# A change to a kernel

A Trainium2 kernel in raw Bass. Each change is traced through the code before it is run; then its result is given, and at the end why.

## The inputs

From the reference program:

~~~python
D_MODEL = 2048
BATCH = 1
SEQ = 256
DEPTH = 1
HEAD_DIM = 128
N_SB_HEADS = 8
N_NSA_HEADS = 8
N_NSA_KV = 2
NSA_GROUP = N_NSA_HEADS // N_NSA_KV
SB_WIDTH = N_SB_HEADS * HEAD_DIM
NSA_WIDTH = N_NSA_HEADS * HEAD_DIM
KV_WIDTH = N_NSA_KV * HEAD_DIM
MIX_WIDTH = SB_WIDTH + NSA_WIDTH
N_GATES = 3 * N_NSA_HEADS
IN_SPLITS = (SB_WIDTH, SB_WIDTH, SB_WIDTH, NSA_WIDTH, KV_WIDTH, KV_WIDTH, KV_WIDTH, KV_WIDTH, KV_WIDTH, KV_WIDTH, N_GATES)
IN_COLS = sum(IN_SPLITS)
Q_BLOCK = 128
CMP_BLOCK = 32
CMP_STRIDE = 16
CMP_HIDDEN = 256
SEL_BLOCK = 64
N_SELECT = 16
SEL_Q_CHUNK = 32
WINDOW = 512
N_BUCKETS = 32
MAX_DISTANCE = 128
PEER_HEADS = 8
PEER_N_KEYS = 128
PEER_N_EXPERTS = PEER_N_KEYS * PEER_N_KEYS
PEER_D_KEY = 256
PEER_TOPK = 16
PEER_TOKEN_CHUNK = 128
EPS = 1e-6
NEG = -1e30
BIG = 1e30
kernel_name = 'hybrid_sb_nsa_peer_layer'
_drawn_inputs = setup_inputs
def setup_inputs(seed: int = 0) -> dict:
    key = jax.random.key(seed)
    ks = jax.random.split(key, 19)
    f32 = jnp.float32
    L = DEPTH
    def nrm(k, shape, scale):
        return jax.random.normal(k, shape, f32) * scale
    def gain(k, shape):
        return 1.0 + 0.02 * jax.random.normal(k, shape, f32)
    return {
        'x': nrm(ks[0], (BATCH, SEQ, D_MODEL), 1.0),
        'norm1_g': gain(ks[1], (L, D_MODEL)),
        'w_in': nrm(ks[2], (L, D_MODEL, IN_COLS), D_MODEL ** -0.5),
        'cmp_pe': nrm(ks[3], (L, CMP_BLOCK, HEAD_DIM), 0.2),
        'cmp_k_w1': nrm(ks[4], (L, CMP_BLOCK * HEAD_DIM, CMP_HIDDEN), (CMP_BLOCK * HEAD_DIM) ** -0.5),
        'cmp_k_w2': nrm(ks[5], (L, CMP_HIDDEN, HEAD_DIM), CMP_HIDDEN ** -0.5),
        'cmp_v_w1': nrm(ks[6], (L, CMP_BLOCK * HEAD_DIM, CMP_HIDDEN), (CMP_BLOCK * HEAD_DIM) ** -0.5),
        'cmp_v_w2': nrm(ks[7], (L, CMP_HIDDEN, HEAD_DIM), CMP_HIDDEN ** -0.5),
        'q_norm_g': gain(ks[8], (L, HEAD_DIM)),
        'k_norm_g': gain(ks[9], (L, HEAD_DIM)),
        'rel_bias_table': nrm(ks[10], (N_BUCKETS, N_NSA_HEADS), 0.5),
        'sb_out_g': gain(ks[11], (L, SB_WIDTH)),
        'nsa_out_g': gain(ks[12], (L, NSA_WIDTH)),
        'w_out': nrm(ks[13], (L, MIX_WIDTH, D_MODEL), MIX_WIDTH ** -0.5),
        'norm2_g': gain(ks[14], (L, D_MODEL)),
        'peer_w_query': nrm(ks[15], (L, D_MODEL, PEER_HEADS * PEER_D_KEY), D_MODEL ** -0.5),
        'peer_sub_keys': nrm(ks[16], (L, PEER_HEADS, 2, PEER_N_KEYS, PEER_D_KEY // 2), (PEER_D_KEY // 2) ** -0.5),
        'peer_expert_u': nrm(ks[17], (L, PEER_N_EXPERTS, D_MODEL), D_MODEL ** -0.5),
        'peer_expert_v': nrm(ks[18], (L, PEER_N_EXPERTS, D_MODEL), 0.5),
    }
def setup_inputs(seed=0):
    import zlib
    import numpy as np
    out = dict(_drawn_inputs(seed))
    spreads = {}
    factors = {'q_norm_g': 3.388,
     'k_norm_g': 3.317,
     'sb_out_g': 28.928,
     'nsa_out_g': 29.453,
     'norm2_g': 16.037}
    for name, (base, spread) in spreads.items():
        noise = np.random.default_rng([zlib.crc32(name.encode()), seed]).standard_normal(out[name].shape)
        drawn = base * np.exp(spread * noise) if base else spread * noise
        out[name] = jnp.asarray(drawn.astype(out[name].dtype))
    for name, factor in factors.items():
        out[name] = (out[name] * factor).astype(out[name].dtype)
    return out
~~~

## The kernel

This version passes the check below. Parts that the changes do not touch are left out, as marked.

~~~python
from contextlib import ExitStack
import numpy as np
import concourse.bass as bass
from concourse import mybir
ALU = mybir.AluOpType
ACT = mybir.ActivationFunctionType
F32 = mybir.dt.float32
F32R = mybir.dt.float32r
U32 = mybir.dt.uint32
AX_X = mybir.AxisListType.X
P = 128
T = 256
D = 2048
TT = T // P
KC = D // P
HD = 128
# ... lines 17 to 19 left out
IN_COLS = 5656
EPS = 1e-6
# ... lines 22 to 27 left out
TOPK = 16
HP = 2 * NH
# ... lines 30 to 32 left out
N_GATES = IN_COLS - COL_GATE
G_NORM1, G_NORM2, G_MIX, G_Q, G_K, G_PE = 0, 16, 32, 48, 49, 50
G_ALL = G_PE + CMP_BLOCK
RAW = 4
SPLIT = 2
STEP = 1024
CHUNK = 512
W_IN_CHUNKS = COL_GATE // CHUNK
STEPS_PER_CHUNK = D * CHUNK // P // STEP
TAIL_STEPS = 2
TAIL_K = KC // TAIL_STEPS
W_CHUNKS = D // CHUNK
CMP_STEPS = 2 * CMP_BLOCK * HD * CMP_HIDDEN // P // STEP
CMP_L = STEP // CMP_HIDDEN
# ... lines 47 to 57 stand in the diff
BIAS_AFTER, BIAS_APART = 12, 4
BESIDE = 3
# ... lines 60 to 63 left out
HALF = STEPS_PER_CHUNK // 2
OUT_ORDER = ([(c, n) for n0 in (0, HALF) for c in range(2) for n in range(n0, n0 + HALF)] +
             [(c, n) for c in range(2, W_CHUNKS) for n in range(STEPS_PER_CHUNK)])
OUT_BANK = (5, 0, 6, 2)
X1_TURNED = {19: 0, 22: 1, 29: 2}
OUT_BESIDE = {3: 0, 6: 1, 9: 2, 12: 3}
OUT_READY = {2: 0, 4: 1, 6: 2, 9: 3, 12: 4, 15: 5}
BIG = 128 * T
HEADS = TT * NH
# ... lines 73 to 78 stand in the diff
def picks_to(t):
    return TOPK * max(n + 1 for n in range(HEADS) if place_of(n)[0] == t)
# ... lines 81 to 84 left out
RING = 8
# ... lines 86 to 103 left out
def layer(nc, x, norm1_g, w_in, cmp_pe, cmp_k_w1, cmp_k_w2, cmp_v_w1, cmp_v_w2, q_norm_g, k_norm_g,
          rel_bias_table, sb_out_g, nsa_out_g, w_out, norm2_g, peer_w_query, peer_sub_keys,
          peer_expert_u, peer_expert_v, onehot, out):
    with ExitStack() as ctx:
        at_sbuf = {}
        def sb(name, shape, dt=F32):
# ... lines 110 to 112 left out
        def sem(name):
            if name not in sems:
                sems[name] = ctx.enter_context(nc.semaphore(name))
            return sems[name]
        bias_dram = nc.dram_tensor("bias_dram", [NH, SHIFTS, BIAS_W + 1], F32, kind="Internal").ap()
        big = sb("big", [P, BIG])
        raw = sb("raw", [P, RAW, STEP])
        split_hi = sb("split_hi", [P, SPLIT, STEP], F32R)
        split_lo = sb("split_lo", [P, SPLIT, STEP], F32R)
        assert at_sbuf["split_lo"] == at_sbuf["split_hi"] + 4 * SPLIT * STEP
        spare = nc.alloc_sbuf_tensor_at("spare", [P, RAW, STEP], F32, offset=at_sbuf["split_hi"])
        ht = sb("ht", [P, KC, 2 * T], F32R)
        more_rows = nc.alloc_sbuf_tensor_at("more_rows", [P, OLD_HT, D], F32, offset=at_sbuf["ht"])
        ident = sb("ident", [P, P])
        iota = sb("iota", [P, P])
        gain_cols = sb("gain_cols", [P, G_ALL])
# ... lines 129 to 136 left out
        ps = ctx.enter_context(nc.psum_tensor("ps", [P, 8, 512], F32))
        psf = ps[:, :, :].rearrange("p b n -> p (b n)")
# ... lines 139 to 143 left out
        ssq = tiny(8)
        x1_ssq = tiny(TT * W_CHUNKS)
        rstd = tiny(8)
# ... lines 147 to 162 left out
        def part(n, at=None):
            a = at_big[0] if at is None else at
            at_big[0] = a + n
            assert a + n <= BIG
            return big[:, a:a + n]
        X = part(TT * D).rearrange("p (t d) -> p t d", t=TT)
        A_PROJ = TT * D
        PROJ = part(TT * IN_COLS).rearrange("p (t n) -> p t n", t=TT)
        MIX = part(TT * D).rearrange("p (t d) -> p t d", t=TT)
        A_XN = A_PROJ + TT * IN_COLS + TT * D
        XN = part(TT * D).rearrange("p (t d) -> p t d", t=TT)
# ... lines 174 to 184 left out
        KVC = part(2 * NG * T).rearrange("p (b g n) -> p b g n", b=2, g=NG)
        W2S = part(512).rearrange("p (w n) -> p w n", w=4)
        neg_tri, neg_ones, before = part(P), part(P), part(P)
# ... lines 188 to 202 left out
        TABLE = MIX[0:N_BUCKETS, 0, 1024:1024 + NH]
        ONEHOT = MIX[0:N_BUCKETS, 1, 0:BIAS_W]
        PQT = part(HP * T, A_PROJ).rearrange("p (w n) -> p w n", w=HP)
# ... lines 206 to 208 left out
        gain_row2 = part(D)
        ring = [part(D) for _ in range(2)]
# ... lines 211 to 218 stand in the diff
        head_topi = part(2 * TOPK).bitcast(U32).rearrange("p (s k) -> p s k", s=2)
        head_topf = part(2 * TOPK).rearrange("p (s k) -> p s k", s=2)
# ... lines 221 to 230 left out
        wq_k = peer_w_query[0].rearrange("(k p) n -> p k n", p=P)
# ... lines 232 to 234 left out
        hi_done, split_done, split_free = sem("hi_done"), sem("split_done"), sem("split_free")
        acc_free = sem("acc_free")
        cmp_used = sem("cmp_used")
# ... lines 238 to 243 stand in the diff
        def turned_at(use, k):
            if use == 0:
                return (4, 6, 2, 4)[k // 4] * 512 + k % 4 * T
# ... lines 247 to 254 stand in the diff
        def query_step(m):
            c, r = divmod(m, 4 * TOPK)
            s, rest = divmod(r - 4, 5)
            return (c + 1, s) if c < W_CHUNKS - 1 and rest == 0 and 0 <= s < STEPS_PER_CHUNK else None
        QUERY_OUT = {4 * TOPK * (c - 1) + 41: c for c in range(1, W_CHUNKS)}
# ... lines 260 to 263 left out
        def _(sp):
            def load(slot, src, shape=None):
                dst = raw[:, slot, :]
                if shape:
                    dst = dst[:, 0:shape[0] * shape[1]].rearrange("p (a b) -> p a b", a=shape[0])
                sp.dma_start(dst, src).then_inc(raw_loaded[slot], 16)
            def chunk(src_k, c, signal, first):
                for s in range(STEPS_PER_CHUNK):
                    if first is not None or s >= RAW:
                        sp.wait_ge(signal, (0 if first is None else first) + s - (RAW if first is None else 0) + 1)
                    load(s % RAW, src_k[:, 2 * s:2 * s + 2, bass.ds(c * CHUNK, CHUNK)], (2, CHUNK))
# ... lines 275 to 288 left out
            for s in range(RAW, STEPS_PER_CHUNK):
                sp.wait_ge(split_done, SP_IN + s - RAW + 1)
                load(s % RAW, win_k[:, 2 * s:2 * s + 2, 0:CHUNK], (2, CHUNK))
            sp.dma_start(W_TAIL, win_k[:, :, COL_GATE:IN_COLS]).then_inc(sem("tail_loaded"), 16)
            for v, w2 in enumerate((cmp_k_w2, cmp_v_w2)):
# ... lines 294 to 299 stand in the diff
                elif s < 2 * RAW:
                    sp.wait_ge(split_free, SP_OUT + SPLIT)
                else:
                    sp.wait_ge(cmp_used, s - 2 * RAW + 1)
                w1 = (cmp_k_w1, cmp_v_w1)[s % 2][0].rearrange("(l p) n -> p l n", p=P)
                l = CMP_L * (s // 2)
                src = w1[:, l:l + CMP_L, :]
                if s // RAW % 2 == 0:
                    load(s % RAW, src, (CMP_L, CMP_HIDDEN))
                else:
                    sp.dma_start(spare[:, s % RAW, :].rearrange("p (a b) -> p a b", a=CMP_L), src).then_inc(spare_loaded[s % RAW], 16)
            for p, (c, n) in enumerate(OUT_ORDER):
                if p < RAW:
                    sp.wait_ge(cmp_used, 2 * RAW + p + 1)
# ... lines 314 to 329 stand in the diff
            sp.wait_ge(added, PICKS)
            sp.dma_start(out_rows[:, 1, V_PE:D], X[:, 1, V_PE:D]).then_inc(out_stored, 16)
            sp.wait_ge(sem("out_ready"), 2)
            sp.dma_start(out_rows[:, 1, 0:V_PE], X[:, 1, 0:V_PE]).then_inc(out_stored, 16)
            sp.wait_ge(out_stored, 16 * 3)
        @block.gpsimd
        def _(pool):
            made = sem("constants")
            pool.memset(ident[:], 0.0).then_inc(made, 1)
# ... lines 339 to 353 left out
            def power(n, v):
                pool.wait_ge(sem("mean_square"), n)
                pool.tensor_tensor(v, v, minus_half[0:v.shape[0], 0:v.shape[1]], ALU.pow).then_inc(sem("inverse_rms"), 1)
# ... lines 357 to 360 left out
            for b in range(P // SHIFTS):
                pool.wait_ge(split_done, SP_IN + BIAS_AFTER + BIAS_APART * b)
                pool.dma_start(BIAS[b * SHIFTS:(b + 1) * SHIFTS],
                               bass.AP(tensor=bias_dram.tensor, offset=P - b * SHIFTS,
                                       ap=[[BIAS_W, SHIFTS], [SHIFTS * (BIAS_W + 1), NH], [1, 384]])).then_inc(sem("bias_loaded"), 16)
            power(2, nrstd[:, 0:TT * NH])
            pool.wait_ge(sem("sb_turned"), 2)
            for v in range(2):
                pool.memset(PROJ[:, v, 0:CMP_BLOCK * 64], 0.0).then_inc(sem("blocks_cleared"), 1)
            power(3, nrstd[:, TT * NH:24])
# ... lines 371 to 377 stand in the diff
                    pool.wait_ge(dotted, n - v_before(n))
                if v_before(n) > 0:
                    pool.wait_ge(added, v_before(n))
                    pool.wait_ge(pe_added, v_before(n))
            for m in range(STEPS):
                if m < PICKS:
                    g = u_place(m)
                    if m in (0, 8):
# ... lines 386 to 391 stand in the diff
                if m >= LAG:
                    g = v_place(m - LAG)
                    ring_free(g)
                    pool.indirect_dma_start(ring[g % RING], None, v_table,
                                            bass.IndirectOffsetOnAxis(pick_row[:, m - LAG:m - LAG + 1], 0)).then_inc(gathered[g % RING], 16)
        @block.scalar
        def _(act):
            act_step = sem("act_step")
            steps = [0]
            def link(ins):
                steps[0] += 1
                ins.then_inc(act_step, 1)
                act.wait_ge(act_step, steps[0])
            def loaded_at(slot, uses):
                act.wait_ge(raw_loaded[slot], 16 * uses)
            def hi_steps(uses0, n0, a, b):
                for s in range(a, b):
                    loaded_at(s % RAW, uses0 + (s // RAW + 1))
                    act.wait_ge(split_free, n0 + s + 1)
                    act.activation(split_hi[:, s % SPLIT, :], raw[:, s % RAW, :], ACT.Copy).then_inc(hi_done, 1)
            def turned_hi(use, gain0, k0=0, k1=KC):
                for k in range(k0, k1):
# ... lines 414 to 420 stand in the diff
            def scale_rows(n, src, a=0, b=D, r=1):
                act.wait_ge(sem("inverse_rms"), n)
                act.activation(XN[:, 1, a:b], src[:, 1, a:b], ACT.Copy, scale=rstd[:, r:r + 1]).then_inc(sem("rows_normed"), 1)
            for src, row, n in ((norm2_g[0], G_NORM2, 16), (sb_out_g[0], G_MIX, 8),
                                (nsa_out_g[0], G_MIX + 8, 8), (q_norm_g[0], G_Q, 1), (k_norm_g[0], G_K, 1)):
                act.dma_start(gain_rows[row:row + n, :], src.rearrange("(a n) -> a n", n=P)).then_inc(sem("gains_loaded"), 16)
# ... lines 427 to 474 left out
            def q_out(b):
                act.wait_ge(sem("q_turned"), b + 1)
                act.activation(QT.rearrange("p h n -> p (h n)")[:, b * 1024:(b + 1) * 1024], psf[:, 0:2 * 512], ACT.Copy,
                               scale=gain_cols[:, G_Q:G_Q + 1]).then_inc(sem("q_ready"), 1)
# ... lines 479 to 481 left out
            for t in range(TT):
                v = slice(t * N_GATES, (t + 1) * N_GATES)
                act.activation(gates[:, v], ps[:, 2, T + t * N_GATES:T + (t + 1) * N_GATES], ACT.Exp,
                               scale=x_minus[:, t:t + 1]).then_inc(sem("gate_exp"), 1)
# ... lines 486 to 516 left out
            for i in range(ROUNDS + 1):
# ... lines 518 to 526 left out
                if i in (6, 8, 10, 12):
                    j = (i - 6) // 2
                    act.wait_ge(sem("cmp_p_turned"), j + 1)
                    act.activation(PCT[0:NC, 4 * j:4 * j + 4, :].rearrange("p b n -> p (b n)"), ps[0:NC, 7, :], ACT.Copy).then_inc(sem("cmp_pt"), 1)
# ... lines 531 to 533 left out
            squares(MIX[:, 1, 1024:2048], ssq[:, 3:4])
            hi_out(6)
            act.wait_ge(sem("act_squares"), 3)
# ... lines 537 to 542 stand in the diff
                    half = (p - 14) // 2
                    act.wait_ge(sem("keys_turned"), half + 1)
                    b = 4 if half else 2
# ... lines 546 to 558 stand in the diff
                act.wait_ge(head_step, (n + 1) * HEAD_OPS)
                t = place_of(n)[0]
                act.activation(v, v, ACT.Exp, scale=rstd[:, t:t + 1], accum_out=exp_sum[:, n:n + 1]).then_inc(sem("head_exp"), 1)
            def head_gelu(n):
                act.wait_ge(dotted, (n + 1) * TOPK)
                t = place_of(n)[0]
                act.activation(pick_act[:, n * TOPK:(n + 1) * TOPK], pick_dot[:, n * TOPK:(n + 1) * TOPK],
                               ACT.Gelu_apprx_tanh, scale=rstd[:, t:t + 1]).then_inc(sem("head_acted"), 1)
            def pick_diag(m):
                if m % TOPK == 0:
                    act.wait_ge(sem("head_weighted"), m // TOPK + 1)
# ... lines 570 to 587 stand in the diff
                if m >= LAG:
                    pick_diag(m - LAG)
        @block.vector
        def _(dve):
            dve_step = sem("dve_step")
            steps = [0]
            def link(ins):
                steps[0] += 1
                ins.then_inc(dve_step, 1)
                dve.wait_ge(dve_step, steps[0])
            def flag(name, n=1):
                dve.sem_inc(sem(name), n)
            def lo(slot, n, width=STEP):
                dve.wait_ge(hi_done, n + 1)
                dve.tensor_tensor(split_lo[:, slot % SPLIT, 0:width], raw[:, slot, 0:width],
                                  split_hi[:, slot % SPLIT, 0:width].bitcast(F32), ALU.subtract).then_inc(split_done, 1)
            norms = [0]
            def inverse_rms(dst, sums, n):
                norms[0] += 1
                dve.tensor_scalar(dst, sums, 1.0 / n, EPS, ALU.mult, ALU.add).then_inc(sem("mean_square"), 1)
                dve.wait_ge(sem("inverse_rms"), norms[0])
            def squares(src, dst, dump=None):
                if dump is None:
                    dump = XN[:, 0, 0:src.shape[1]]
                return dve.tensor_tensor_reduce(dump, src, src, 1.0, 0.0, ALU.mult, ALU.add, dst)
            def scale_rows(src, a=0, b=D, r=0):
                dve.tensor_scalar(XN[:, 0, a:b], src[:, 0, a:b], rstd[:, r:r + 1], None, ALU.mult).then_inc(sem("rows_normed"), 1)
            def turned_lo(use, gain0, k0=0, k1=KC):
                for k in range(k0, k1):
# ... lines 617 to 625 stand in the diff
            def to_proj(c, parity, n_end):
                dve.wait_ge(split_free, n_end + 2)
                for t in range(TT):
                    ins = dve.tensor_scalar(PROJ[:, t, bass.ds(c * CHUNK, CHUNK)], ps[:, 2 * parity + t, 0:CHUNK], x_rstd[:, t:t + 1],
                                            None, ALU.mult)
                ins.then_inc(acc_free, 1)
            dve.sem_inc(acc_free, 2)
            turned_lo(0, G_NORM1, 0, 4)
# ... lines 634 to 658 left out
                dve.tensor_scalar(nrstd[:, a:b], nssq[:, a:b], 1.0 / HD, EPS, ALU.mult, ALU.add).then_inc(sem("mean_square"), 1)
# ... lines 660 to 663 left out
                dve.wait_ge(sem("inverse_rms"), norms[0])
# ... lines 665 to 670 left out
            def blocks():
                pe = gain_cols[:, G_PE:G_ALL].unsqueeze(2).broadcast_to([P, CMP_BLOCK, NC])
                dve.wait_ge(sem("blocks_cleared"), 2)
                for v in range(2):
                    for g in range(NG):
                        src = KVC[:, v, g, :]
# ... lines 677 to 709 left out
            dve.tensor_scalar(x_rstd, ssq[:, 0:TT], 1.0 / D, EPS, ALU.mult, ALU.add).then_inc(sem("mean_square"), 1)
            dve.wait_ge(sem("inverse_rms"), norms[0])
# ... lines 712 to 742 left out
                    dve.wait_ge(sem("inverse_rms"), norms[0])
# ... lines 744 to 764 left out
            dve.tensor_scalar(rstd[:, 0:TT], ssq[:, 0:TT], 2.0 / D, EPS, ALU.mult, ALU.add).then_inc(sem("mean_square"), 1)
# ... lines 766 to 771 left out
            dve.wait_ge(sem("inverse_rms"), norms[0])
# ... lines 773 to 808 left out
                    dve.tensor_scalar(krstd[0:NC], kssq[0:NC], 1.0 / HD, EPS, ALU.mult, ALU.add).then_inc(sem("mean_square"), 1)
                if i == 1:
                    dve.wait_ge(sem("inverse_rms"), norms[0])
# ... lines 812 to 857 left out
            dve.tensor_scalar(rstd[:, TT:2 * TT], ssq[:, TT:2 * TT], 2.0 / D, EPS, ALU.mult, ALU.add).then_inc(sem("mean_square"), 1)
            lo(6 % RAW, SP_OUT + 6)
            dve.wait_ge(sem("inverse_rms"), norms[0])
            scale_rows(MIX, D // 2, D, 2)
            lo(7 % RAW, SP_OUT + 7)
            turned_lo(1, G_MIX, KC // 2, KC)
            def to_x1(c):
                dve.wait_ge(split_free, SP_OUT + OUT_ORDER.index((c, STEPS_PER_CHUNK - 1)) + 1 + 2)
# ... lines 866 to 914 stand in the diff
                def after(k):
                    dve.wait_ge(head_step, head * HEAD_OPS + k)
                lo8, hi8 = slice(0, 8), slice(8, 16)
                if part == 0:
                    dve.wait_ge(sem("scores"), head + 1)
                    for s in range(2):
                        done(dve.max(head_top[:, s, lo8], score_at(head, s)))
                elif part == 1:
# ... lines 923 to 1008 left out
            def pick_add(m):
# ... lines 1010 to 1015 left out
                v = X[:, t, V_PE:D]
                dve.scalar_tensor_tensor(out=v, in0=row[:, V_PE:D], scalar=pick_w[:, m:m + 1], in1=v, op0=ALU.mult, op1=ALU.add).then_inc(added, 1)
            def tile_out(t):
                dve.wait_ge(pe_added, picks_to(t))
                v = X[:, t, 0:V_PE]
                dve.tensor_tensor(v, v, psf[:, t * V_PE:(t + 1) * V_PE], ALU.add).then_inc(sem("out_ready"), 1)
# ... lines 1022 to 1027 stand in the diff
            dve.wait_ge(sem("first_step"), first_step[0] - 1)
            dve.max_index(head_pos[:, 8:16], head_best[:, 8:16], head_sums).then_inc(sem("first_step"), 1)
            dve.tensor_tensor(pick_exp[:, 0:TOPK], head_best, head_best[:, 0:1].broadcast_to([P, TOPK]), ALU.subtract).then_inc(sem("first_exp"), 1)
            first_rows(1)
# ... lines 1032 to 1046 stand in the diff
                    for part in parts_at(n, k):
                        head_part(n + 1, part)
# ... lines 1049 to 1059 left out
        def _(pe):
# ... lines 1061 to 1067 left out
                        ins.then_inc(sem("rows_turned"), 1)
            def gemm_step(acc, slot, ks, width, n):
                pe.wait_ge(split_done, n + 1)
                for j, k in enumerate(ks):
                    w_h = split_hi[:, slot, j * width:(j + 1) * width]
                    w_l = split_lo[:, slot, j * width:(j + 1) * width]
                    for t in range(TT):
                        h_h = ht[:, k, t * P:(t + 1) * P]
                        h_l = ht[:, k, T + t * P:T + (t + 1) * P]
# ... lines 1077 to 1081 left out
                pe.wait_ge(sem("ht_lo"), KC * use + max(2 * s + 2, 4))
            def gemm_chunk(ch, parity, n0, use):
                pe.wait_ge(acc_free, ch + 1)
                acc = [ps[:, 2 * parity + t, :] for t in range(TT)]
# ... lines 1086 to 1154 left out
                        ins.then_inc(sem("rows_turned"), 1)
            turn_x(0)
            turn_x(1)
            acc = [ps[:, t, :] for t in range(TT)]
            pe.wait_ge(acc_free, 1)
            for s in range(STEPS_PER_CHUNK):
                pe.wait_ge(sem("ht_lo"), 2 * s + 2)
# ... lines 1162 to 1202 left out
            for s in range(TAIL_STEPS):
                pe.wait_ge(split_done, SP_TAIL + s + 1)
                for j in range(TAIL_K):
                    k = TAIL_K * s + j
                    w_h = split_hi[:, s, j * N_GATES:(j + 1) * N_GATES]
                    w_l = split_lo[:, s, j * N_GATES:(j + 1) * N_GATES]
                    acc = ps[0:N_GATES, 2, 0:T]
# ... lines 1210 to 1291 left out
            pe.wait_ge(sem("ht_lo"), KC + 4)
# ... lines 1293 to 1310 left out
            pe.wait_ge(sem("ht_lo"), KC + 8)
# ... lines 1312 to 1324 left out
            turn_rows(1, 4, KC // 2, KC)
            out_step(6)
            out_step(7)
            def turn_keys(half):
                b = 4 if half else 2
# ... lines 1330 to 1344 stand in the diff
                    pe.wait_ge(sem("keys_loaded"), 16)
                    turn_keys(0)
                if p == 15:
                    pe.wait_ge(sem("x1_ready"), 1)
# ... lines 1349 to 1413 stand in the diff
            def pick_add(m):
                t = place_of(m // TOPK)[0]
                first = min(n for n in range(HEADS) if place_of(n)[0] == t) * TOPK
                row = row_here(pe, v_place(m))
                pe.wait_ge(sem("diag_made"), m + 1)
                for c in range(0, V_PE, 512):
# ... lines 1420 to 1438 stand in the diff
                    queries(*query_step(m))
# ... lines 1440 to 1464 left out
~~~

## The check

Each version is built for the chip and then run in the instruction-level simulator with its race detector on. The run must end, and the outputs must be finite and agree with the reference within bounds. A version can fail by a data race, a semaphore race, a deadlock, NaN or inf, wrong values, a read of memory that it has not written, or a refusal by the build. The simulator fills memory that was never written with NaN and refuses most reads of bytes that still belong to an earlier tile.

## Change 1, to the kernel above

~~~diff
--- before.py
+++ after.py
@@ -47,11 +47,10 @@
 RAW_IN = 0
 RAW_CMP = RAW_IN + W_IN_CHUNKS * STEPS_PER_CHUNK
 RAW_OUT = RAW_CMP + CMP_STEPS // 2
-RAW_QUERY = RAW_OUT + W_CHUNKS * STEPS_PER_CHUNK
 SP_IN = 0
 SP_TAIL = SP_IN + W_IN_CHUNKS * STEPS_PER_CHUNK
 SP_OUT = SP_TAIL + TAIL_STEPS
-SP_QUERY = SP_OUT + W_CHUNKS * STEPS_PER_CHUNK
+SP_END = SP_OUT + W_CHUNKS * STEPS_PER_CHUNK
 CH_IN, CH_TAIL = 0, W_IN_CHUNKS
 BIAS_W = 512
 SHIFTS = 16
@@ -73,6 +72,10 @@
 HEAD_STEPS = STEPS_PER_CHUNK // 2
 HEAD_K = KC // HEAD_STEPS
 HEAD_OPS = 26
+QUERY_PLACES = 3 * RAW
+QUERY_STEPS = W_CHUNKS * STEPS_PER_CHUNK
+QUERY_AT = {16 + 2 * n: n for n in range(RAW)}
+LAST_STEPS = SPLIT
 PICKS = HEADS * TOPK
 def place_of(n):
     return n // 2 % TT, 2 * (n // (2 * TT)) + n % 2
@@ -211,8 +214,8 @@
         assert at_big[0] <= A_XN
         ring += [more_rows[:, i, :] for i in range(OLD_HT)]
         ring += [key_rows, gain_row2]
-        ht2 = nc.alloc_sbuf_tensor_at("ht2", [P, KC, 2 * T], F32R, offset=at_sbuf["big"] + 4 * (A_XN + TT * D))
-        part(KC * 2 * T, A_XN + TT * D)
+        x1t = part(KC * T, A_XN + TT * D).rearrange("p (k n) -> p k n", k=KC)
+        ahead = part(RAW * STEP).rearrange("p (s n) -> p s n", s=RAW)
         head_s = part(2 * NKEYS).rearrange("p (s n) -> p s n", s=2)
         head_sums = part(TOPK * TOPK)
         head_top = part(2 * TOPK).rearrange("p (s k) -> p s k", s=2)
@@ -238,6 +241,10 @@
         out_stored = sem("out_stored")
         gathered = [sem(f"gathered{i}") for i in range(RING)]
         head_step, dotted, added, pe_added = sem("head_step"), sem("dotted"), sem("added"), sem("pe_added")
+        query_loaded = [sem(f"query_loaded{i}") for i in range(QUERY_PLACES)]
+        query_used = sem("query_used")
+        def query_place(n):
+            return (ahead, raw, spare)[n % QUERY_PLACES // RAW][:, n % RAW, :]
         def row_here(eng, g):
             eng.wait_ge(gathered[g % RING], 16 * (g // RING + 1))
             return ring[g % RING]
@@ -247,8 +254,6 @@
             if use == 1 and k >= KC // 2:
                 return (2, 3, 4, 7)[(k - KC // 2) // 2] * 512 + k % 2 * T
             return 4 * 512 + k % 4 * T
-        def turned(use):
-            return ht2 if use == 2 else ht
         def score_at(head, s):
             o = head % 2 * 2 * NKEYS + s * NKEYS
             return ps[:, 6 + head % 4 // 2, o:o + NKEYS]
@@ -294,6 +299,14 @@
                 sp.dma_start(W2S[:, 2 * v:2 * v + 2, :], w2[0].rearrange("(f p) n -> p f n", p=P)).then_inc(sem("w2_loaded"), 16)
             with sp.Fori(1, W_IN_CHUNKS) as c:
                 chunk(win_k, c, split_done, c * STEPS_PER_CHUNK - RAW)
+            def load_query(n):
+                c, q = divmod(n, STEPS_PER_CHUNK)
+                if c:
+                    src, a = wq_k[:, 2 * q:2 * q + 2, c * CHUNK:(c + 1) * CHUNK], 2
+                else:
+                    h, q = divmod(q, HEAD_STEPS)
+                    src, a = wq_k[:, HEAD_K * q:HEAD_K * (q + 1), h * 2 * HD:(h + 1) * 2 * HD], HEAD_K
+                sp.dma_start(query_place(n).rearrange("p (a b) -> p a b", a=a), src).then_inc(query_loaded[n % QUERY_PLACES], 16)
             for s in range(CMP_STEPS):
                 if s < RAW:
                     sp.wait_ge(split_done, SP_TAIL - RAW + s + 1)
@@ -314,16 +327,20 @@
                 else:
                     sp.wait_ge(split_done, SP_OUT + p - RAW + 1)
                 load(p % RAW, wout_k[:, 2 * n:2 * n + 2, c * CHUNK:(c + 1) * CHUNK], (2, CHUNK))
+                if p in QUERY_AT:
+                    load_query(QUERY_AT[p])
                 if p == 9:
                     sp.wait_ge(sem("nsa_out"), 1)
                     sp.dma_start(SK, peer_sub_keys[0].rearrange("h s n d -> n (h s) d")).then_inc(sem("keys_loaded"), 16)
                     sp.dma_start(gain_row2, norm2_g.broadcast_to([P, D])).then_inc(sem("gain_row_loaded"), 16)
-            for n in range(STEPS_PER_CHUNK):
-                h, q = divmod(n, HEAD_STEPS)
-                sp.wait_ge(split_done, SP_QUERY + n - RAW + 1)
-                load(n % RAW, wq_k[:, HEAD_K * q:HEAD_K * (q + 1), h * 2 * HD:(h + 1) * 2 * HD], (HEAD_K, 2 * HD))
-            with sp.Fori(1, W_CHUNKS) as c:
-                chunk(wq_k, c, split_done, c * STEPS_PER_CHUNK + SP_QUERY - RAW)
+            for n in range(RAW, QUERY_STEPS):
+                if n < 2 * RAW:
+                    sp.wait_ge(split_done, SP_END - 2 * RAW + n + 1)
+                elif n == 2 * RAW:
+                    sp.wait_ge(split_free, SP_END + SPLIT)
+                elif n >= QUERY_PLACES:
+                    sp.wait_ge(query_used, n - QUERY_PLACES + 1)
+                load_query(n)
             sp.wait_ge(sem("out_ready"), 1)
             sp.wait_ge(added, picks_to(0))
             sp.dma_start(out_rows[:, 0, :], X[:, 0, :]).then_inc(out_stored, 16)
@@ -371,7 +388,7 @@
             power(4, rstd[:, 0:TT])
             power(5, krstd[0:NC])
             power(6, rstd[:, TT:2 * TT])
-            power(7, rstd[:, 0:TT])
+            power(7, rstd[:, 0:1])
             def ring_free(g):
                 n = g - RING + 1
                 if n - v_before(n) > 0:
@@ -386,6 +403,12 @@
                         pool.wait_ge(sem("first_rows"), m // 8 + 1)
                     elif m % TOPK == 0:
                         pool.wait_ge(head_step, (m // TOPK + 1) * HEAD_OPS)
+                    if g == 2:
+                        pool.wait_ge(split_free, SP_END + SPLIT)
+                    if g == RING - 1:
+                        pool.wait_ge(sem("rows_gained"), TT * W_CHUNKS)
+                    if m == TOPK - 4:
+                        power(8, rstd[:, 1:2])
                     ring_free(g)
                     pool.indirect_dma_start(ring[g % RING], None, u_table,
                                             bass.IndirectOffsetOnAxis(pick_row[:, m:m + 1], 0)).then_inc(gathered[g % RING], 16)
@@ -414,7 +437,7 @@
                     if k % 2 == 0:
                         act.wait_ge(sem("rows_turned"), (KC // 2) * use + k // 2 + 1)
                     o = turned_at(use, k)
-                    act.activation(turned(use)[:, k, 0:T], psf[:, o:o + T], ACT.Copy,
+                    act.activation(ht[:, k, 0:T], psf[:, o:o + T], ACT.Copy,
                                    scale=gain_cols[:, gain0 + k:gain0 + k + 1]).then_inc(sem("ht_hi"), 1)
             def squares(src, dst):
                 act.activation(XN[:, 1, 0:src.shape[1]], src, ACT.Square, accum_out=dst).then_inc(sem("act_squares"), 1)
@@ -537,6 +560,12 @@
             scale_rows(6, MIX, D // 2, D, 3)
             hi_out(7)
             turned_hi(1, G_MIX, KC // 2, KC)
+            def x1_columns(c):
+                act.wait_ge(sem("x1_turned1"), c + 1)
+                for k in range(4 * c, 4 * c + 4):
+                    o = 5 * 512 + k % 4 * P
+                    ins = act.activation(x1t[:, k, P:T], psf[:, o:o + P], ACT.Copy, scale=gain_cols[:, G_NORM2 + k:G_NORM2 + k + 1])
+                ins.then_inc(sem("x1t_ready1"), 1)
             for p in range(8, len(OUT_ORDER)):
                 hi_out(p)
                 if p in (14, 16):
@@ -546,13 +575,9 @@
                     act.activation(SKT[:, half * NH:(half + 1) * NH, :].rearrange("p w n -> p (w n)"), psf[:, b * 512:(b + 2) * 512],
                                    ACT.Copy).then_inc(sem("keys_ready"), 1)
                 if p in X1_TURNED:
-                    c = X1_TURNED[p]
-                    turned_hi(2, G_NORM2, 4 * c, 4 * c + 4)
-            hi_steps(RAW_QUERY // RAW, SP_QUERY, 0, SPLIT)
-            turned_hi(2, G_NORM2, 12, KC)
-            hi_steps(RAW_QUERY // RAW, SP_QUERY, SPLIT, STEPS_PER_CHUNK)
+                    x1_columns(X1_TURNED[p])
             def query_out(c):
-                act.wait_ge(split_free, SP_QUERY + (c + 1) * STEPS_PER_CHUNK + 2)
+                act.wait_ge(query_used, (c + 1) * STEPS_PER_CHUNK)
                 act.activation(PQT[:, 4 * c:4 * c + 4, :].rearrange("p w n -> p (w n)"), psf[:, 4 * 512:6 * 512], ACT.Copy).then_inc(sem("pq_ready"), 1)
             def head_exp(n):
                 v = pick_exp[:, n * TOPK:(n + 1) * TOPK]
@@ -570,18 +595,21 @@
                 if m >= DIAGS:
                     act.wait_ge(pe_added, m - DIAGS + 1)
                 act.activation(diag[:, m % DIAGS, :], ident[:, :], ACT.Copy, scale=pick_w[:, m:m + 1]).then_inc(sem("diag_made"), 1)
+            for h in range(2):
+                act.wait_ge(sem("first_queries"), h + 1)
+                act.activation(PQT[:, 2 * h:2 * h + 2, 0:P], ps[:, 2 * h, 0:2 * P].rearrange("p (w n) -> p w n", w=2), ACT.Copy).then_inc(sem("pq_first"), 1)
+            x1_columns(W_CHUNKS - 1)
+            act.wait_ge(query_used, STEPS_PER_CHUNK)
+            act.activation(PQT[:, 0:4, P:T], ps[:, 1, :].rearrange("p (w n) -> p w n", w=4), ACT.Copy).then_inc(sem("pq_first"), 1)
             act.wait_ge(sem("inverse_rms"), 7)
             head_exp(0)
-            act.wait_ge(split_free, SP_QUERY + STEPS_PER_CHUNK + 2)
-            act.activation(PQT[:, 2:4, :].rearrange("p w n -> p (w n)"), ps[:, 2, :], ACT.Copy).then_inc(sem("pq_ready"), 1)
             for m in range(STEPS):
                 n, k = divmod(m, TOPK)
-                if query_step(m):
-                    c, s = query_step(m)
-                    hi_steps(c * 2 + RAW_QUERY // RAW, c * STEPS_PER_CHUNK + SP_QUERY, s, s + 1)
                 if m in QUERY_OUT:
                     query_out(QUERY_OUT[m])
                 if k == 12 and n + 1 < HEADS:
+                    if n == 1:
+                        act.wait_ge(sem("inverse_rms"), 8)
                     head_exp(n + 1)
                 if k == 1 and 0 < n <= HEADS:
                     head_gelu(n - 1)
@@ -617,9 +645,9 @@
                     o = turned_at(use, k)
                     if k % 2 == 0:
                         dve.wait_ge(sem("ht_hi"), KC * use + k + 2)
-                    dve.scalar_tensor_tensor(out=turned(use)[:, k, T:2 * T], in0=psf[:, o:o + T],
+                    dve.scalar_tensor_tensor(out=ht[:, k, T:2 * T], in0=psf[:, o:o + T],
                                              scalar=gain_cols[:, gain0 + k:gain0 + k + 1],
-                                             in1=turned(use)[:, k, 0:T].bitcast(F32), op0=ALU.mult,
+                                             in1=ht[:, k, 0:T].bitcast(F32), op0=ALU.mult,
                                              op1=ALU.subtract).then_inc(sem("ht_lo"), 1)
             def bank_pair(parity, width):
                 return ps[:, 2 * parity:2 * parity + 2, 0:width]
@@ -866,49 +894,45 @@
                 v = X[:, :, c * CHUNK:(c + 1) * CHUNK]
                 dve.tensor_tensor(v, v, ps[:, OUT_BANK[c]:OUT_BANK[c] + TT, :], ALU.add).then_inc(sem("x1_ready"), 1)
                 dve.wait_ge(sem("x1_ready"), c + 1)
-            def x1_squares(c):
-                for t in range(TT):
-                    ins = squares(X[:, t, c * CHUNK:(c + 1) * CHUNK], x1_ssq[:, t * W_CHUNKS + c:t * W_CHUNKS + c + 1],
-                                  MIX[:, t, 0:CHUNK])
-                if c == W_CHUNKS - 1:
-                    link(ins)
-            def x1_gained(c):
-                for t in range(TT):
-                    v = slice(c * CHUNK, (c + 1) * CHUNK)
-                    dve.tensor_tensor(XN[:, t, v], X[:, t, v], gain_row2[:, v], ALU.mult).then_inc(sem("rows_gained"), 1)
+            def x1_squares(c, t):
+                return squares(X[:, t, c * CHUNK:(c + 1) * CHUNK], x1_ssq[:, t * W_CHUNKS + c:t * W_CHUNKS + c + 1], MIX[:, t, 0:CHUNK])
+            def x1_mean_square(t):
+                link(dve.tensor_reduce(ssq[:, t:t + 1], x1_ssq[:, t * W_CHUNKS:(t + 1) * W_CHUNKS], AX_X, ALU.add))
+                norms[0] += 1
+                dve.tensor_scalar(rstd[:, t:t + 1], ssq[:, t:t + 1], 1.0 / D, EPS, ALU.mult, ALU.add).then_inc(sem("mean_square"), 1)
+            def x1_gained(c, t):
+                v = slice(c * CHUNK, (c + 1) * CHUNK)
+                dve.tensor_tensor(XN[:, t, v], X[:, t, v], gain_row2[:, v], ALU.mult).then_inc(sem("rows_gained"), 1)
+            def x1_columns(c):
+                dve.wait_ge(sem("x1_turned0"), c + 1)
+                gain = gain_cols[:, G_NORM2 + 4 * c:G_NORM2 + 4 * c + 4].unsqueeze(2).broadcast_to([P, 4, P])
+                dve.tensor_tensor(x1t[:, 4 * c:4 * c + 4, 0:P], ps[:, 4, :].rearrange("p (k n) -> p k n", k=4), gain, ALU.mult).then_inc(sem("x1t_ready0"), 1)
+            def last_x1(t):
+                if t:
+                    dve.wait_ge(split_free, SP_END + SPLIT)
+                else:
+                    dve.wait_ge(sem("last_out"), 1)
+                v = X[:, t, (W_CHUNKS - 1) * CHUNK:]
+                dve.tensor_tensor(v, v, ps[:, OUT_BANK[W_CHUNKS - 1] + t, :], ALU.add).then_inc(sem("x1_last"), 1)
+                dve.wait_ge(sem("x1_last"), t + 1)
             for p in range(8, len(OUT_ORDER)):
                 lo(p % RAW, SP_OUT + p)
                 if p in (13, 17, 25):
                     to_x1((13, 17, 25).index(p))
-                if p in (14, 18, 27):
-                    x1_squares((14, 18, 27).index(p))
+                for t in range(TT):
+                    if p in (14, 18, 27):
+                        x1_squares((14, 18, 27).index(p), t)
                 if p in X1_TURNED:
-                    c = X1_TURNED[p]
-                    turned_lo(2, G_NORM2, 4 * c, 4 * c + 4)
-                if p in (20, 23, 30):
-                    dve.wait_ge(sem("gain_row_loaded"), 16)
-                    x1_gained((20, 23, 30).index(p))
-            def query_sum(t):
-                dve.wait_ge(split_free, SP_QUERY + HEAD_STEPS + 2)
-                v = slice(t * P, (t + 1) * P)
-                w = slice(T + t * P, T + (t + 1) * P)
-                dve.tensor_copy(PQT[:, 0:2, v], ps[:, 0:2, w]).then_inc(sem("pq_low"), 1)
-                dve.wait_ge(sem("pq_low"), t + 1)
-                dve.tensor_tensor(PQT[:, 0:2, v], PQT[:, 0:2, v], ps[:, 0:2, v], ALU.add).then_inc(sem("pq_summed"), 1)
-            lo(0, SP_QUERY)
-            to_x1(W_CHUNKS - 1)
-            lo(1, SP_QUERY + 1)
-            turned_lo(2, G_NORM2, 12, KC)
-            lo(2, SP_QUERY + 2)
-            lo(3, SP_QUERY + 3)
-            x1_gained(W_CHUNKS - 1)
-            x1_squares(W_CHUNKS - 1)
-            lo(4 % RAW, SP_QUERY + 4)
-            link(dve.tensor_reduce(ssq[:, 0:TT], x1_ssq.rearrange("p (t c) -> p t c", t=TT), AX_X, ALU.add))
-            norms[0] += 1
-            dve.tensor_scalar(rstd[:, 0:TT], ssq[:, 0:TT], 1.0 / D, EPS, ALU.mult, ALU.add).then_inc(sem("mean_square"), 1)
-            query_sum(0)
-            lo(5 % RAW, SP_QUERY + 5)
+                    x1_columns(X1_TURNED[p])
+                for t in range(TT):
+                    if p in (20, 23, 30):
+                        dve.wait_ge(sem("gain_row_loaded"), 16)
+                        x1_gained((20, 23, 30).index(p), t)
+            last_x1(0)
+            link(x1_squares(W_CHUNKS - 1, 0))
+            x1_columns(W_CHUNKS - 1)
+            x1_mean_square(0)
+            x1_gained(W_CHUNKS - 1, 0)
             def head_part(head, part):
                 def done(ins):
                     ins.then_inc(head_step, 1)
@@ -1022,6 +1046,8 @@
             for part in range(6):
                 head_part(0, part)
             first_rows(0)
+            last_x1(1)
+            x1_gained(W_CHUNKS - 1, 1)
             dve.wait_ge(head_step, 16)
             first_step[0] += 2
             dve.max(head_best[:, 8:16], head_sums).then_inc(sem("first_step"), 1)
@@ -1032,15 +1058,11 @@
             dve.wait_ge(sem("first_exp"), 1)
             dve.wait_ge(sem("first_rows"), 2)
             dve.sem_inc(head_step, HEAD_OPS - 16)
-            query_sum(1)
-            for n in (6, 7):
-                lo(n % RAW, SP_QUERY + n)
+            link(x1_squares(W_CHUNKS - 1, 1))
+            x1_mean_square(1)
             dve.wait_ge(sem("rows_gained"), TT * W_CHUNKS)
             for m in range(STEPS):
                 n, k = divmod(m, TOPK)
-                if query_step(m):
-                    c, s = query_step(m)
-                    lo(s % RAW, SP_QUERY + c * STEPS_PER_CHUNK + s)
                 if m < PICKS:
                     pick_dot_of(m)
                 if n + 1 < HEADS:
@@ -1330,15 +1352,32 @@
                 for w in range(NH):
                     ins = pe.transpose(psf[:, b * 512 + w * P:b * 512 + (w + 1) * P], SK[:, half * NH + w, :], ident[:, :])
                 ins.then_inc(sem("keys_turned"), 1)
-            def turn_x1(c):
-                pe.wait_ge(sem("x1_ready"), c + 1)
+            def turn_x1(c, t):
+                if c < W_CHUNKS - 1:
+                    pe.wait_ge(sem("x1_ready"), c + 1)
+                else:
+                    pe.wait_ge(sem("x1_last"), t + 1)
+                if c:
+                    pe.wait_ge(sem(f"x1t_ready{t}"), c)
                 for k in range(4 * c, 4 * c + 4):
-                    for t in range(TT):
-                        o = turned_at(2, k) + t * P
-                        ins = pe.transpose(psf[:, o:o + P], X[:, t, k * P:(k + 1) * P], ident[:, :])
-                    if k % 2:
-                        ins.then_inc(sem("rows_turned"), 1)
-            for p in range(8, len(OUT_ORDER)):
+                    o = (4 + t) * 512 + k % 4 * P
+                    ins = pe.transpose(psf[:, o:o + P], X[:, t, k * P:(k + 1) * P], ident[:, :])
+                ins.then_inc(sem(f"x1_turned{t}"), 1)
+            def out_tile(p, t):
+                c, n = OUT_ORDER[p]
+                pe.wait_ge(split_done, SP_OUT + p + 1)
+                for j in range(2):
+                    k = 2 * n + j
+                    w_h = split_hi[:, p % SPLIT, j * CHUNK:(j + 1) * CHUNK]
+                    w_l = split_lo[:, p % SPLIT, j * CHUNK:(j + 1) * CHUNK]
+                    h_h = ht[:, k, t * P:(t + 1) * P]
+                    h_l = ht[:, k, T + t * P:T + (t + 1) * P]
+                    acc = ps[:, OUT_BANK[c] + t, :]
+                    pe.matmul(acc, h_h, w_h, start=k == 0, stop=False)
+                    pe.matmul(acc, h_h, w_l, start=False, stop=False)
+                    ins = pe.matmul(acc, h_l, w_h, start=False, stop=k == KC - 1)
+                return ins
+            for p in range(8, len(OUT_ORDER) - LAST_STEPS):
                 if p < 2 * STEPS_PER_CHUNK:
                     pe.wait_ge(sem("ht_lo"), KC + 2 * OUT_ORDER[p][1] + 2)
                 if p == 13:
@@ -1349,65 +1388,52 @@
                     turn_keys(1)
                 if p == 18:
                     pe.wait_ge(sem("keys_ready"), 2)
-                    turn_x1(0)
+                    for t in range(TT):
+                        turn_x1(0, t)
                 if p == 21:
-                    pe.wait_ge(sem("ht_lo"), 2 * KC + 4)
-                    turn_x1(1)
+                    for t in range(TT):
+                        turn_x1(1, t)
                 if p == 28:
-                    pe.wait_ge(sem("ht_lo"), 2 * KC + 8)
-                    turn_x1(2)
+                    for t in range(TT):
+                        turn_x1(2, t)
                 out_step(p)
-            def first_queries(n):
-                pe.wait_ge(split_done, SP_QUERY + n + 1)
-                for j in range(HEAD_K):
-                    k = HEAD_K * n + j
+            def first_queries(h, t, bank, k0=0, k1=KC):
+                for k in range(k0, k1):
+                    n = h * HEAD_STEPS + k // HEAD_K
+                    if k % HEAD_K == 0:
+                        pe.wait_ge(query_loaded[n], 16)
+                    if k % 4 == 0:
+                        pe.wait_ge(sem(f"x1t_ready{t}"), k // 4 + 1)
                     for w in range(2):
-                        o = j * 2 * HD + w * HD
-                        w_h = split_hi[:, n % SPLIT, o:o + HD]
-                        w_l = split_lo[:, n % SPLIT, o:o + HD]
-                        if k < KC - 1:
-                            pe.matmul(ps[:, w, :], w_h, ht2[:, k, :], start=k == 0, stop=False)
-                            ins = pe.matmul(ps[:, w, 0:T], w_l, ht2[:, k, 0:T], start=False, stop=False)
-                        else:
-                            pe.matmul(ps[:, w, 0:T], w_l, ht2[:, k, 0:T], start=False, stop=False)
-                            ins = pe.matmul(ps[:, w, :], w_h, ht2[:, k, :], start=False, stop=True)
-                ins.then_inc(split_free, 1)
-            def next_queries(n):
-                pe.wait_ge(split_done, SP_QUERY + n + 1)
-                for j in range(HEAD_K):
-                    k = HEAD_K * (n - HEAD_STEPS) + j
-                    for w in range(2):
-                        o = j * 2 * HD + w * HD
-                        w_h = split_hi[:, n % SPLIT, o:o + HD]
-                        w_l = split_lo[:, n % SPLIT, o:o + HD]
-                        acc = ps[:, 2, w * T:(w + 1) * T]
-                        pe.matmul(acc, w_h, ht2[:, k, 0:T], start=k == 0 and w == 0, stop=False, skip_group_check=True)
-                        pe.matmul(acc, w_l, ht2[:, k, 0:T], start=False, stop=False, skip_group_check=True)
-                        ins = pe.matmul(acc, w_h, ht2[:, k, T:2 * T], start=False, stop=k == KC - 1, skip_group_check=True)
-                ins.then_inc(split_free, 1)
+                        o = k % HEAD_K * 2 * HD + w * HD
+                        a = (2 * h * t + w) * P
+                        ins = pe.matmul(ps[:, bank, a:a + P], query_place(n)[:, o:o + HD], x1t[:, k, t * P:(t + 1) * P],
+                                        start=k == 0 and w == 0 and not (t and h), stop=k == KC - 1, skip_group_check=True)
+                    if t and k % HEAD_K == HEAD_K - 1:
+                        ins.then_inc(query_used, 1)
+                return ins
             def queries(c, n):
-                pe.wait_ge(split_done, SP_QUERY + c * STEPS_PER_CHUNK + n + 1)
+                m = c * STEPS_PER_CHUNK + n
+                pe.wait_ge(query_loaded[m % QUERY_PLACES], 16 * (m // QUERY_PLACES + 1))
                 if n == 0 and c > 1:
-                    pe.wait_ge(sem("pq_ready"), c)
+                    pe.wait_ge(sem("pq_ready"), c - 1)
                 for j in range(2):
                     k = 2 * n + j
                     for w in range(4):
                         o = j * CHUNK + w * HD
-                        w_h = split_hi[:, n % SPLIT, o:o + HD]
-                        w_l = split_lo[:, n % SPLIT, o:o + HD]
                         acc = ps[:, 4 + w // 2, w % 2 * T:(w % 2 + 1) * T]
-                        pe.matmul(acc, w_h, ht2[:, k, 0:T], start=k == 0 and w % 2 == 0, stop=False, skip_group_check=True)
-                        pe.matmul(acc, w_l, ht2[:, k, 0:T], start=False, stop=False, skip_group_check=True)
-                        ins = pe.matmul(acc, w_h, ht2[:, k, T:2 * T], start=False, stop=k == KC - 1, skip_group_check=True)
-                ins.then_inc(split_free, 1)
+                        ins = pe.matmul(acc, query_place(m)[:, o:o + HD], x1t[:, k, :], start=k == 0 and w % 2 == 0, stop=k == KC - 1, skip_group_check=True)
+                ins.then_inc(query_used, 1)
             def head_scores(head):
                 t, h = place_of(head)
+                if head == 1:
+                    pe.wait_ge(head_step, 6)
                 if head >= 4:
                     pe.wait_ge(head_step, (head - 4) * HEAD_OPS + 6)
-                if h == 0:
-                    pe.wait_ge(sem("pq_summed"), t + 1)
+                if h < 2:
+                    pe.wait_ge(sem("pq_first"), 3 if t else h + 1)
                 else:
-                    pe.wait_ge(sem("pq_ready"), h // 2 + 1)
+                    pe.wait_ge(sem("pq_ready"), h // 2)
                 for s in range(2):
                     ins = pe.matmul(score_at(head, s), PQT[:, 2 * h + s, t * P:(t + 1) * P], SKT[:, 2 * h + s, :], start=True, stop=True)
                 ins.then_inc(sem("scores"), 1)
@@ -1420,19 +1446,22 @@
                     ins = pe.matmul(psf[:, t * V_PE + c:t * V_PE + c + 512], diag[:, m % DIAGS, :], row[:, c:c + 512],
                                     start=m == first, stop=m == picks_to(t) - 1)
                 ins.then_inc(pe_added, 1)
-            for n in range(HEAD_STEPS - 1):
-                pe.wait_ge(sem("ht_lo"), 2 * KC + HEAD_K * (n + 1))
-                first_queries(n)
-                if n == 0:
-                    pe.wait_ge(sem("ht_lo"), 2 * KC + 12)
-                    turn_x1(W_CHUNKS - 1)
-            pe.wait_ge(sem("ht_lo"), 3 * KC)
-            first_queries(HEAD_STEPS - 1)
+            for p in range(len(OUT_ORDER) - LAST_STEPS, len(OUT_ORDER)):
+                ins = out_tile(p, 0)
+            ins.then_inc(sem("last_out"), 1)
+            first_queries(0, 0, 0, 0, KC // 2)
+            turn_x1(W_CHUNKS - 1, 0)
+            first_queries(0, 0, 0, KC // 2, KC).then_inc(sem("first_queries"), 1)
+            for p in range(len(OUT_ORDER) - LAST_STEPS, len(OUT_ORDER)):
+                ins = out_tile(p, 1)
+                ins.then_inc(split_free, 1)
             head_scores(0)
-            pe.wait_ge(sem("x1_ready"), W_CHUNKS)
-            for n in range(HEAD_STEPS, STEPS_PER_CHUNK):
-                next_queries(n)
+            first_queries(1, 0, 2).then_inc(sem("first_queries"), 1)
             head_scores(1)
+            turn_x1(W_CHUNKS - 1, 1)
+            first_queries(0, 1, 1)
+            pe.wait_ge(sem("x1t_ready1"), W_CHUNKS)
+            first_queries(1, 1, 1)
             for m in range(STEPS):
                 n, k = divmod(m, TOPK)
                 if query_step(m):
~~~

### Trace

1. The diff, hunk by hunk.
 - Constants: the `RAW_QUERY`/`SP_QUERY` counts go; `SP_END`, `QUERY_PLACES = 12`, `QUERY_AT = {16:0, 18:1, 20:2, 22:3}` and `LAST_STEPS = 2` arrive.
 - Layout: `ht2` (8192 words) becomes `x1t` (4096) plus `ahead` (4096).
 - Semaphores: `query_loaded[12]` and `query_used` are new; `query_place` spans `ahead`, `raw`, `spare`.
 - SP: query weights are loaded raw by `load_query`, unsplit.
 - Pool: `power(7)` covers one column, `power(8)` the other; new waits at `g == 2` and `g == 7`.
 - ACT: `x1_columns` (bank 5), `pq_first` copies from banks 0, 2 and 1; no query hi steps.
 - DVE: squares, mean squares and gains go per tile; `last_x1`, `x1_columns` (bank 4); the tile 1 work moves after `first_rows(0)`.
 - PE: `out_tile` for the last two steps per tile, fp32 query matmuls, reordered heads.

2. Layout of `x1t` and `ahead`. 16*256 + 4*1024 = 8192 = 16*512, the old `ht2` extent, so later parts keep their addresses. `ahead` is now filled from p = 16, earlier than the old `ht2` tail. SP has by then passed `sp.wait_ge(sem("nsa_out"), 1)` at p = 9. The earlier tenants of those words are declared in left-out lines, so this is not settled further.

3. Query loads. n = 4 waits `split_done` for `SP_END - 3`, which is step 28, the last user of raw slot 0; n = 7 waits `SP_END`. n = 8 enters `spare`, which overlays both split buffers, and waits `split_free` for `SP_END + SPLIT`. `split_free` carries an offset of 2, as in `OUT_ORDER.index(...) + 1 + 2`, so this means all output matmuls are done. n = 12 waits `query_used` for 1. Tile 1's `first_queries` increments it at k%4 == 3: 4 per h, 8 in all, in n order. Each slot is therefore released after its last read.

4. PSUM. The last output chunk uses banks 2 and 3. `first_queries(0,0,0)` uses bank 0, drained at `x1_ready` 2, which `turn_x1(1, t)` has waited for. `first_queries(1,0,2)` overwrites bank 2 after `turn_x1(3,0)` waited `x1_last` 1. In bank 1, h = 0 sets `start` at k = 0, w = 0; h = 1 sets none, and its columns 256 to 511 have cleared bits. The Trainium skill states that a matmul without `first_mm` overwrites where the bit is clear, so the sums are right. Banks 4 and 5 are handed over by `x1t_ready0/1` before each next turn and before `queries`. Does head 1's score write meet DVE's reading of head 0 in bank 6? `pe.wait_ge(head_step, 6)` orders it.

5. Deadlock check. PE: tile 0 of the last steps, `last_out`; DVE `last_x1(0)`; PE turns, DVE `x1_columns(3)`, PE ends h = 0 and tile 1, then `head_scores(0)` needs `pq_first` 1 from ACT. DVE runs six head parts, `first_rows(0)`, then `last_x1(1)`, whose `split_free` wait was met before `head_scores(0)`. PE `turn_x1(3,1)` follows `x1_last` 2. `mean_square` 8 comes before DVE's pick loop, so Pool's `power(8)` at m = 12 is served. ACT waits `inverse_rms` 8 before `head_exp(2)`, the first t = 1 head. No cycle appears.

6. Ring slots. Slots 2 to 5 overlay `ht`; `g == 2` waits for all output matmuls. Slot 7 is `gain_row2`; `g == 7` waits `rows_gained` 8, and the count is 6 + 1 + 1 = 8. Slots 0 and 1 get no new wait. Where do they lie, and does any DVE work moved late touch them?

7. Addresses relative to `A_PROJ`: `PQT` is 16*256 = 4096 words, at 0. `MIX` starts at TT*IN_COLS = 11312, and its row 1 at 13360. Between `PQT` and `gain_row2` stand left-out lines. The names `key_rows` (a ring row, so 2048 words) and `SKT` (16*128 = 2048) are used and declared nowhere printed; placed there they give 8192. Then `gain_row2` is 8192 to 10240, `ring[0]` 10240 to 12288 and `ring[1]` 12288 to 14336, which satisfies `assert at_big[0] <= A_XN` (15408). The assertion itself tolerates rows running through `MIX`.

8. On that layout `MIX[:, 0, 0:512]` is 11312 to 11824, inside `ring[0]`, and `MIX[:, 1, 0:512]` is 13360 to 13872, inside `ring[1]`. `x1_squares` dumps its elementwise product exactly there: `MIX[:, t, 0:CHUNK]`. Formerly all squares preceded `head_part(0, ...)` and `first_rows(0)`, so Pool's gathers came after them.

9. Now, by hand: DVE runs `x1_squares(3, 0)` before the head parts, which is still ordered. Then `first_rows(0)` comes, and Pool passes `pool.wait_ge(sem("first_rows"), m // 8 + 1)` at m = 0. m = 0 gathers into `ring[0]`, m = 1 into `ring[1]`. `ring_free` for these has n = -7 and -6, before any row has been used, and the new waits name only g = 2 and g = 7. DVE meanwhile goes through `last_x1(1)`, `x1_gained(3,1)`, `first_rows(1)`, and only then `link(x1_squares(W_CHUNKS - 1, 1))`, which writes `MIX[:, 1, 0:512]`.

10. Is there a wait between them? DVE's waits on that stretch are `split_free`, `x1_last`, `head_step`, `first_step`, `first_exp` and `first_rows`; none is `gathered`. Pool's gather of m = 1 waits for nothing that comes after the square. So a DMA write of the gathered row and a DVE write of the dump hit the same 512 words per partition unordered. If the gather lands first, the row that `pick_dot_of(1)` reads is also spoiled.

11. Does the finding depend on unseen lines? If one 2048-word part were absent, `ring[1]` would be 10240 to 12288 and would miss row 1 of `MIX`. The printed uses of both `key_rows` and `SKT` make two parts the natural reading, but it is an inference.

12. Other new operands: `x1t` products read one PSUM tensor and one broadcast SBUF tensor, which VectorE may do; both matmul operands are fp32 and the output fp32 in PSUM. `rstd[:, 0:1]` and `rstd[:, 1:2]` are written separately, each before its ACT use. These close.

13. Weighing: the remaining reorderings have their waits. The one uncovered move is the tile 1 square after Pool has been released, with its dump in `ring[1]`. It should be reported as a race whatever the timing, ahead of any value error. The forecast is a data race, with the doubt of step 11.

Verdict before the run: it fails with a data race (chance of passing: 17 in 100).

### Result

The version failed with a data race.

~~~text
RaceCondition: Single-core race (core 0)
WRITE(big) without proper synchronization with prior op WRITE(big) that updates gathered1 to 16, but this WRITE only waited on gathered1 >= 0. The prior op is SDMA packets on SWDGE queue 0 (qPoolDynamic) engines 0,1,2,3,4,5,6,7,8,9,10,11,12,13,14,15 (#10 on engine 0).
Prior Instruction I-367 :  PL DMACopy out=[dt.float32@big_set+16384:[[32768, 128], [1, 2048]]] in=[dt.float32@in_peer_expert_u_set:[[2048, 16384], [1, 2048]], dt.uint32@pick_row_set+1:[[256, 128], [1, 1]], R[Pool_last_index_365]] queue=qPoolDynamic mode=Copy oob_is_err=True cce_op=AluOpType.bypass single_packet=False ant_dge_precooked=False  update:S[gathered1]+=16
Current Instruction I-5217 : DVE TENSOR_TENSOR_REDUCE out=[dt.float32@big_set+17456:[[32768, 128], [1, 512]], dt.float32@small_set+15:[[320, 128], [1, 1]]] in=[dt.float32@big_set+3584:[[32768, 128], [1, 512]], dt.float32@big_set+3584:[[32768, 128], [1, 512]], 0, 1] isa_opcode=174 verify=True op_name=TENSOR_TENSOR_REDUCE rd1_en=True subdim=0 shape=CustomDveShape.TTSS imm2=0.0 row=1 perf_max=0 stateful=False 
~~~

## Trying a fix

Steps 8 to 10 found it. With `A_PROJ` 4096, gather `I-367` writes `ring[1]`, 16384 to 18432; DVE's square `I-5217` dumps at 17456, `MIX[:, 1, 0:512]`. The repair needs a dump outside gathered rows: the `XN` chunk that `x1_gained(W_CHUNKS - 1, 1)` writes next.

~~~diff
--- before.py
+++ after.py
@@ -896,5 +896,7 @@
                 dve.wait_ge(sem("x1_ready"), c + 1)
             def x1_squares(c, t):
-                return squares(X[:, t, c * CHUNK:(c + 1) * CHUNK], x1_ssq[:, t * W_CHUNKS + c:t * W_CHUNKS + c + 1], MIX[:, t, 0:CHUNK])
+                v = slice(c * CHUNK, (c + 1) * CHUNK)
+                dump = XN[:, t, v] if c == W_CHUNKS - 1 else MIX[:, t, 0:CHUNK]
+                return squares(X[:, t, v], x1_ssq[:, t * W_CHUNKS + c:t * W_CHUNKS + c + 1], dump)
             def x1_mean_square(t):
                 link(dve.tensor_reduce(ssq[:, t:t + 1], x1_ssq[:, t * W_CHUNKS:(t + 1) * W_CHUNKS], AX_X, ALU.add))
@@ -1048,4 +1050,5 @@
             first_rows(0)
             last_x1(1)
+            link(x1_squares(W_CHUNKS - 1, 1))
             x1_gained(W_CHUNKS - 1, 1)
             dve.wait_ge(head_step, 16)
@@ -1059,5 +1062,4 @@
             dve.wait_ge(sem("first_rows"), 2)
             dve.sem_inc(head_step, HEAD_OPS - 16)
-            link(x1_squares(W_CHUNKS - 1, 1))
             x1_mean_square(1)
             dve.wait_ge(sem("rows_gained"), TT * W_CHUNKS)
~~~

The last squares now dump at `XN[:, t, 1536:2048]`, outside both ring parts. Each is linked before `x1_gained` overwrites that chunk, and tile 1's square still follows the `x1_last` wait on `X`. Semaphore totals are unchanged, and no wait on another engine moves. The dump takes space that the gain writes anyway. The remaining risk is a second fault further into the reordered heads or query loads, which the stopped run never reached. Chance of passing: 77 in 100.

The patched version passed the check.

The run confirms that the patched version has no such race and that its values agree; it was not run on a chip. The patch cures the fault by address. It gives up the late place of tile 1's square, now ahead of `first_rows(1)`; tile 0's dump was already ordered, and no hunk was tested alone. "needs a dump outside gathered rows" is too strict: issuing `last_x1(1)` and then the linked square before `first_rows(0)` would also order it.

## Why change 1 failed

The rule is that an engine's write to bytes that a DMA also writes must either finish before the DMA is issued, or come after the DMA's completion and after the last read of what it brought. The Trainium skill's DMA page gives the completion semaphore as the ordering that a kernel author has.

Before the change every square ran ahead of `first_rows(0)`, so Pool's wait on `first_rows` kept the gather behind the dumps. On a chip, a row landing before the dump could be spoiled ahead of `pick_dot_of(1)` (not run).

The trace in hindsight. The forecast was right, by the right cause. Steps 8 to 10 decided it, and they hold. Step 7 rested on left-out lines, inferring that `key_rows` and `SKT` stand before `gain_row2`; the address in the message confirms the resulting place of `ring[1]` and so settles the doubt of step 11. The trace named no second fault, and the patched version showed none in the check.

To carry over. When a change moves an instruction past the signal that releases another engine or a DMA, compute the addresses of everything that instruction reads or writes, throwaway dump outputs included, against the buffers that the signal hands over.
